# A change to a kernel

A Trainium2 kernel in raw Bass. Each change is traced through the code before it is run; then its result is given, and at the end why.

## The inputs

From the reference program:

~~~python
D_MODEL = 1024
BATCH = 1
SEQ = 2048
DEPTH = 2
DEC_BATCH = 8
DEC_SEQ = 8
PAST_LEN = 8192
PAGE_SIZE = 128
ATTN_HEADS = 8
KV_HEADS = 2
HEAD_DIM = 64
Q_PER_KV = ATTN_HEADS // KV_HEADS
ATTN_WIDTH = ATTN_HEADS * HEAD_DIM
KV_WIDTH = KV_HEADS * HEAD_DIM
WINDOW = 128
ROPE_THETA = 10000.0
HG_HEADS = 4
HG_DK = 128
HG_DV = 128
HG_KW = HG_HEADS * HG_DK
HG_VW = HG_HEADS * HG_DV
HG_CHUNK = 64
MIX_WIDTH = ATTN_WIDTH + HG_VW
IN_COLS = 2 * ATTN_WIDTH + 2 * KV_WIDTH + 2 * HG_KW + 2 * HG_VW
PLE_DIM = 256
DN_ALPHA = (2 * DEPTH) ** 0.25
DN_BETA = (8 * DEPTH) ** -0.25
NORM_EPS = 1e-5
NEG_INF = -1e30
kernel_name = 'hymba_swa_sink_hgrn2_deepnorm_decode_step'
_drawn_inputs = setup_inputs
def setup_inputs(seed: int = 0) -> dict:
    key = jax.random.key(seed)
    ks = jax.random.split(key, 20)
    cache_w = min(WINDOW, PAST_LEN)
    f32 = jnp.float32
    col_scale = jnp.concatenate([
        jnp.ones((ATTN_WIDTH + KV_WIDTH,), f32),
        jnp.full((KV_WIDTH,), DN_BETA, f32),
        jnp.ones((ATTN_WIDTH + 2 * HG_KW,), f32),
        jnp.full((HG_VW,), DN_BETA, f32),
        jnp.ones((HG_VW,), f32)])
    w_in = jax.random.normal(ks[7], (DEPTH, D_MODEL, IN_COLS), f32) * D_MODEL ** -0.5 * col_scale
    return {
        'x_prompt': jax.random.normal(ks[0], (BATCH, SEQ, D_MODEL), f32),
        'x_sample': jax.random.normal(ks[1], (DEC_BATCH, DEC_SEQ, D_MODEL), f32),
        'cache_k_win': jax.random.normal(ks[2], (DEPTH, DEC_BATCH, cache_w, KV_HEADS, HEAD_DIM), f32),
        'cache_v_win': jax.random.normal(ks[3], (DEPTH, DEC_BATCH, cache_w, KV_HEADS, HEAD_DIM), f32),
        'state_hgrn': 0.3 * jax.random.normal(ks[4], (DEPTH, DEC_BATCH, HG_HEADS, HG_DK, HG_DV), f32),
        'p_prompt': jax.random.normal(ks[5], (DEPTH, BATCH, SEQ, PLE_DIM), f32),
        'p_sample': jax.random.normal(ks[6], (DEPTH, DEC_BATCH, DEC_SEQ, PLE_DIM), f32),
        'w_in': w_in,
        'attn_sinks': 0.5 * jax.random.normal(ks[8], (DEPTH, ATTN_HEADS), f32),
        'attn_norm_g': 1.0 + 0.02 * jax.random.normal(ks[9], (DEPTH, ATTN_WIDTH), f32),
        'hg_lb_logits': 0.5 * jax.random.normal(ks[10], (DEPTH, HG_KW), f32),
        'hg_norm_g': 1.0 + 0.02 * jax.random.normal(ks[11], (DEPTH, HG_VW), f32),
        'w_out': jax.random.normal(ks[12], (DEPTH, MIX_WIDTH, D_MODEL), f32) * MIX_WIDTH ** -0.5 * DN_BETA,
        'ln_g': 1.0 + 0.02 * jax.random.normal(ks[13], (DEPTH, D_MODEL), f32),
        'ln_b': 0.02 * jax.random.normal(ks[14], (DEPTH, D_MODEL), f32),
        'w_ple_proj': jax.random.normal(ks[15], (DEPTH, PLE_DIM, D_MODEL), f32) * PLE_DIM ** -0.5,
        'w_ple_gate': jax.random.normal(ks[16], (DEPTH, D_MODEL, D_MODEL), f32) * D_MODEL ** -0.5,
    }
def setup_inputs(seed=0):
    import zlib
    import numpy as np
    out = dict(_drawn_inputs(seed))
    spreads = {}
    factors = {'attn_sinks': 8.0, 'attn_norm_g': 8.0, 'hg_norm_g': 8.0}
    for name, (base, spread) in spreads.items():
        noise = np.random.default_rng([zlib.crc32(name.encode()), seed]).standard_normal(out[name].shape)
        drawn = base * np.exp(spread * noise) if base else spread * noise
        out[name] = __import__('jax').numpy.asarray(drawn.astype(out[name].dtype))
    for name, factor in factors.items():
        out[name] = (out[name] * factor).astype(out[name].dtype)
    return out
~~~

## The kernel

This version passes the check below. Parts that the changes do not touch are left out, as marked.

~~~python
from contextlib import ExitStack
import numpy as np
import concourse.bass as bass
from concourse import mybir
F32 = mybir.dt.float32
F32R = mybir.dt.float32r
BF16 = mybir.dt.bfloat16
I32 = mybir.dt.int32
ALU = mybir.AluOpType
ACT = mybir.ActivationFunctionType
AX = mybir.AxisListType
P = 128
DEPTH = 2
D = 1024
KC = D // P
SEQ = 2048
DEC_BATCH, DEC_SEQ = 8, 8
DEC = DEC_BATCH * DEC_SEQ
NT = SEQ // P + 1
PAIRS = (NT - 1) // 2
# ... lines 21 to 26 left out
GH, DK = 4, 128
# ... lines 28 to 31 left out
PC = PLE // P
# ... lines 33 to 35 left out
SCALE = HD ** -0.5
TINY = 2.0 ** -60
LEVELS = (64, 32, 16, 8, 4, 2, 1)
NEAR = 32
# ... lines 40 to 47 stand in the diff
    level_mm level_prod level_sub level_took ln_in logf_done lsig_done m_high m_in m_split max_done
    late_done mix_ps mix_st0 mix_st1 ms_done nmax_done normed o_done pT_act pT_dve pT_ps p_high p_in
# ... lines 50 to 57 left out
    def __init__(self, sem, begun=0):
        self.sem, self.begun = sem, begun
    def at(self, value):
        return self.sem, value + self.begun
def following_phase(S, counts):
    return {n: Signal(signal.sem, signal.begun + counts.get(n, 0)) for n, signal in S.items()}
def wait(eng, signal, value):
    if not isinstance(value, int) or value > 0:
        eng.wait_ge(*signal.at(value))
# ... lines 67 to 81 left out
def counted(value, names):
    return {n: value for n in names.split()}
ATTENTION_COUNTS = {
    **counted(NT, "x_split x_high z_kv z_q z_g rope_mul rope_sum v_copied v_moved qkT_ps qkT_sb scores_done pv_done squared"),
    **counted(NT, "ms_done rstd_done scaled gate_done tanh_done gT_ps uT_out"),
    **counted(NT - 1, "attnT_done summed ssq_ps"),
# ... lines 88 to 94 stand in the diff
    **counted(NT, "x_split x_high z_q z_f z_g z_v zqf_sb qf_ps act_abs act_exp act_ln qT_sb lsig_done kx_done bounds_done gap_done"),
    **counted(NT, "gap_exp gap_ln logf_done sum_done sig_done gate_done k_exp v_copied khx_done ends_exp ends_prod near_done"),
# ... lines 97 to 109 stand in the diff
        self.chunks, self.arrived, self.counts, self.rows, self.gain = chunks, arrived, counts, rows, gain
        self.apart = apart
        if apart:
            self.sections = []
            with ExitStack() as space:
                for k, size in enumerate((apart, chunks - apart)):
                    shape = [P, size, cols]
                    with nc.sbuf_tensor(f"{name}_whole{k}", shape, F32) as whole:
# ... lines 118 to 123 left out
        with ExitStack() as space:
            self.low = space.enter_context(nc.sbuf_tensor(name + "_low", shape, F32R))
            self.high = space.enter_context(nc.sbuf_tensor(name + "_high", shape, F32R))
            self.beside = {n: space.enter_context(nc.sbuf_tensor(name + "_" + n, shape, dt)) for n, shape, dt in beside}
    def of(self, c):
        if not self.apart:
            return self.whole[:, c, :], self.low[:, c, :], self.high[:, c, :]
        section, c = (self.sections[0], c) if c < self.apart else (self.sections[1], c - self.apart)
        return [t[:, c, :] for t in section]
# ... lines 133 to 138 stand in the diff
    def round(self, act, S, layer, c):
        act.wait_ge(self.arrived[c], self.counts(c, layer))
        whole, _, high = self.of(c)
        act.activation(high, whole, ACT.Copy,
                       scale=1.0 if self.gain(c) is None else self.gain(c)).then_inc(S["w_high"].sem, 1)
    def remainder(self, eng, S, c):
        whole, low, high = self.of(c)
        high = high.bitcast(F32)
        split = S["w_split"].sem
        eng.wait_ge(*S["w_high"].at(c + 1))
        if self.gain(c) is None:
            eng.tensor_tensor(low, whole, high, ALU.subtract).then_inc(split, 1)
        else:
            eng.scalar_tensor_tensor(out=low, in0=whole, scalar=self.gain(c), in1=high, op0=ALU.mult,
                                     op1=ALU.subtract).then_inc(split, 1)
    def ready(self, pe, S, c):
        pe.wait_ge(*S["w_split"].at(c + 1))
# ... lines 156 to 166 left out
        self.layer, self.dram, self.S, self.weights = layer, dram, S, weights
# ... lines 168 to 172 left out
        S = self.S
        sp.dma_start(self.raw[n][:, :, :], self.dram["xT0" if self.layer == 0 else "xT1"][token_tile(n)])\
            .then_inc((S["x_in0"], S["x_in1"])[n].sem, 16)
    def split_high(self, act, n):
        S = self.S
        act.wait_ge(*(S["x_in0"], S["x_in1"])[n].at(16))
        if n == 0:
            for q in range(4):
                part = act.activation(quarter(self.xh[0][:, :, :], q), strided(self.raw[0][:, :, :], q), ACT.Copy)
        else:
            part = act.activation(self.xh[n][:, :, :], self.raw[n][:, :, :], ACT.Copy)
        part.then_inc(S["x_high"].sem, 1)
    def split_low(self, eng, n):
        S = self.S
# ... lines 187 to 195 left out
        S, w = self.S, self.weights
# ... lines 197 to 204 left out
        S, w = self.S, self.weights
# ... lines 206 to 210 left out
class OutputLead:
# ... lines 212 to 215 left out
            def sb(name, shape, dt=F32):
                return space.enter_context(nc.sbuf_tensor(f"o{layer}_" + name, shape, dt))
# ... lines 218 to 222 left out
            sb("between", [P, 24])
# ... lines 224 to 229 left out
        self.layer, self.dram, self.S, self.weights = layer, dram, S, weights
        raw1, high1, low1 = second
        self.raw, self.high, self.low = (self.mraw, raw1), (mh, high1), (ml, low1)
# ... lines 233 to 239 left out
        for to, name in ((self.ln_g, "ln_g"), (self.ln_b, "ln_b")):
            sp.dma_start(to[:, :], self.dram[name][self.layer].partition_broadcast(P)).then_inc(self.S["ln_in"].sem, 16)
    def split_high(self, act, n):
        act.wait_ge(*self.S["m_in"].at(16 * n + 16))
        wait(act, self.S["mix_ps"], n - 1)
        act.activation(self.high[n % 2][:, :, :], self.raw[n % 2][:, :, :], ACT.Copy).then_inc(self.S["m_high"].sem, 1)
# ... lines 246 to 249 left out
            .then_inc(self.S["m_split"].sem, 1)
# ... lines 251 to 257 left out
    def mix(self, pe, n, c):
# ... lines 259 to 265 stand in the diff
                                low[:, :, half], (c,), c == 0, c == KC - 1)
        if c == KC - 1:
            mm.then_inc(S["mix_ps"].sem, 1)
class AttentionLead:
    def __init__(self, layer, dram, S, weights):
        self.layer, self.dram, self.S, self.weights = layer, dram, S, weights
        self.xh, self.xl = weights.beside["xh0"], weights.beside["xl0"]
    def load(self, sp, first, last):
        self.weights.load(sp, self.dram, self.layer, first, last)
    def round(self, act, first, last):
        for c in range(first, last):
            self.weights.round(act, self.S, self.layer, c)
    def remainder(self, dve, first, last):
        for c in range(first, last):
            self.weights.remainder(dve, self.S, c)
    def split_high(self, act, turned):
        act.activation(self.xh[:, :, :].rearrange("p c t -> p (c t)"), turned[:, :], ACT.Copy).then_inc(self.S["x_high"].sem, 1)
    def split_low(self, dve, turned):
        dve.wait_ge(*self.S["x_high"].at(1))
# ... lines 285 to 291 stand in the diff
            return ctx.enter_context(nc.sbuf_tensor(f"a{layer}_" + name, shape, dt))
        def ps(name, cols):
            return ctx.enter_context(nc.psum_tensor(f"a{layer}_" + name, [P, cols], F32))
# ... lines 295 to 325 left out
        q_dec = qT[:, 0:2, :].rearrange("p a (b h t) -> p (a b) h t", h=4, t=DEC_SEQ)
# ... lines 327 to 334 stand in the diff
                sp.dma_start(xraw[k][:, :, :], dram["xT0" if layer == 0 else "xT1"][token_tile(n)])\
                        .then_inc((S["x_in0"], S["x_in1"])[k].sem, 16)
            def store_mix(j, k):
                n = 2 * j + k
                sp.wait_ge(*S["uT_out"].at(n + 1))
                for s in range(KV):
                    for e in range(2):
                        of, to = slice(HD * s, HD * s + HD), slice(HD * e, HD * e + HD)
# ... lines 343 to 349 left out
                sp.dma_start(to[:, :, :], table[:, :, :]).then_inc(S["tables_in"].sem, 16)
            for to, table in ((behind, dram["masks"][:, 1, 0:P]), (ahead, dram["masks"][:, 2, 0:P]),
                              (dec_rows, dram["masks"][:, 3, :])):
                sp.dma_start(to[:, :], table).then_inc(S["tables_in"].sem, 16)
# ... lines 354 to 365 left out
                sp.dma_start(vn[:, b, :], v[0][rows, :]).then_inc(S["vn_in"].sem, 16)
# ... lines 367 to 369 left out
            for c in range(4):
                for g in range(4):
                    b = 4 * (c % 2) + g
                    to = dram["regroup"][b * DEC_SEQ:(b + 1) * DEC_SEQ, (c // 2) * 256:(c // 2 + 1) * 256]
# ... lines 374 to 378 left out
# ... lines 379 to 389 stand in the diff
# ... lines 390 to 401 left out
# ... lines 402 to 407 stand in the diff
# ... lines 408 to 450 left out
        def _(act):
            def split_high(j, k):
                n = 2 * j + k
                act.wait_ge(*(S["x_in0"], S["x_in1"])[k].at(16 * j + 16))
                wait(act, S["z_g"], n - 1)
                act.activation(xh[k][:, :, :], xraw[k][:, :, :], ACT.Copy).then_inc(S["x_high"].sem, 1)
# ... lines 457 to 486 left out
            def exps(j, k):
                n = 2 * j + k
                for s in range(KV):
# ... lines 490 to 492 left out
                    for h in range(4 * s, 4 * s + 4):
                        act.activation(probs[:, h, :], scores[:, h, own], ACT.Exp, bias=nmax[:, h:h + 1],
                                       scale=SCALE, accum_out=rowsum[:, h:h + 1])
# ... lines 496 to 504 left out
            if layer == 0:
# ... lines 506 to 508 left out
                for c in range(KC):
                    weights.round(act, S, layer, c)
            split_high(0, 1)
# ... lines 512 to 521 stand in the diff
            act.activation(kcT[:, :, :], SC[:, 1024:2048], ACT.Copy).then_inc(S["kcT_sb"].sem, 1)
# ... lines 523 to 552 left out
            rest(j, 0)
# ... lines 554 to 562 stand in the diff
            rest(PAIRS - 1, 1)
# ... lines 564 to 574 left out
        def _(dve):
# ... lines 576 to 662 left out
            def gated(j, k):
# ... lines 664 to 667 left out
                dve.tensor_tensor(mixT[k][:, :, :].rearrange("p j t -> p (j t)"),
                                  attnT[:, :, :].rearrange("p j t -> p (j t)"), T[:, :], ALU.mult)\
# ... lines 670 to 675 stand in the diff
                dve.wait_ge(*prior["yT_st"].at(16 * NT))
            dve.tensor_scalar(nsink[:, :], C["sinks"][:, layer, :], -1.0, None, ALU.mult).then_inc(S["sink_done"].sem, 1)
# ... lines 678 to 690 left out
                                     op0=ALU.is_ge, op1=ALU.add).then_inc(S["masks_done"].sem, 1)
            dve.wait_ge(*S["masks_done"].at(1))
            dve.tensor_scalar(sides[:, 1, :], sides[:, 0, :], -1.0, 1.0, ALU.mult, ALU.add).then_inc(S["masks_done"].sem, 1)
# ... lines 694 to 715 left out
            dve.tensor_scalar(ms[:, :], ssq[:, :], 4.0 / AW, 4.0 * EPS, ALU.mult, ALU.add).then_inc(S["ms_done"].sem, 1)
            dve.wait_ge(*S["rstd_done"].at(1))
            dve.scalar_tensor_tensor(out=u[:, :], in0=attn[:, :], scalar=rstd[:, 0:1], in1=gate[0][:, :],
# ... lines 719 to 739 stand in the diff
# ... lines 740 to 906 left out
            def step(j, k):
                transpose_qk(j, k)
                z_kv(j + k, 1 - k)
                sum_squares(j - 1 + k, 1 - k)
                score(j, k)
                z_q(j + k, 1 - k)
                transpose_gate(j - 1 + k, 1 - k)
                z_g(j + k, 1 - k, 0)
                transpose_probs(j, k)
                z_g(j + k, 1 - k, 1)
                values(j, k)
# ... lines 918 to 951 left out
def recurrence_phase(nc, block, layer, C, dram, S, weights, following, first_part, lead, given, prior):
    wh, wl = weights.high, weights.low
    with ExitStack() as ctx:
        def sb(name, shape, dt=F32):
            return ctx.enter_context(nc.sbuf_tensor(f"r{layer}_" + name, shape, dt))
# ... lines 957 to 1001 left out
        def _(sp):
# ... lines 1003 to 1016 left out
            def store_state(b, k):
# ... lines 1018 to 1024 stand in the diff
            sp.wait_ge(*prior["mix_st0"].at(64 * (PAIRS + 1)))
            sp.wait_ge(*prior["mix_st1"].at(64 * PAIRS))
# ... lines 1027 to 1044 left out
                store_mix(n)
# ... lines 1046 to 1069 stand in the diff
            sp.wait_ge(*S["state_done"].at(NT))
            sp.dma_start(dram["sp"][layer].rearrange("h k v -> k h v"), state[:, :, :]).then_inc(sd_st[0].sem, 16)
            store_mix(NT - 1)
        @block.gpsimd
        def _(pool):
            def split_low(n, k):
                pool.wait_ge(*S["x_high"].at(n + 1))
                wait(pool, S["z_v"], n - 1)
                pool.tensor_tensor(xl[k][:, :, :], xraw[:, :, :], xh[k][:, :, :].bitcast(F32),
                                   ALU.subtract).then_inc(S["x_split"].sem, 1)
# ... lines 1080 to 1143 left out
        def _(act):
            def split_high(n, k):
                wait(act, S["x_in0"], 16 * n)
                wait(act, S["z_v"], n - 1)
                act.activation(xh[k][:, :, :], xraw[:, :, :], ACT.Copy).then_inc(S["x_high"].sem, 1)
# ... lines 1149 to 1177 left out
            def middle(n, levels, after=lambda l: None):
                for l, h in enumerate(levels):
                    act.wait_ge(*S["level_sub"].at(passed(n) + l + 1))
                    act.activation(E[l % 2][:, :], E[l % 2][:, :], ACT.Exp).then_inc(S["level_exp"].sem, 1)
                    if l == 5:
                        copy_uT(n - 1)
                    after(l)
                act.wait_ge(*S["khx_done"].at(n + 1))
                wait(act, S["o_done"], n)
                if first(n):
                    for j in range(2):
                        act.activation(dec_s[:, :, 4 * j:4 * j + 4], G[:, :, DEC_SEQ * j + DEC_SEQ - 1::32], ACT.Exp)
                else:
                    wait(act, S["state_done"], n)
                    act.activation(decay[:, :], G[:, :, P - 1], ACT.Exp)
                act.activation(kh[:, :, :], kh[:, :, :], ACT.Exp)
                act.activation(qG[:, :, :], G[:, :, :], ACT.Exp).then_inc(S["ends_exp"].sem, 1)
# ... lines 1195 to 1240 left out
            def step(n, k, last=False):
# ... lines 1242 to 1261 stand in the diff
            step(1, 1)
            step(2, 0)
            with act.Fori(2, PAIRS) as j:
                step(2 * j - 1, 1)
# ... lines 1266 to 1276 stand in the diff
            copy_khT(n)
            squares(n)
# ... lines 1279 to 1285 stand in the diff
                dve.scalar_tensor_tensor(out=lsig[:, :, :].rearrange("p a c -> p (a c)"), in0=FG[:, :], scalar=0.0,
                                         in1=expo[:, :, :].rearrange("p a c -> p (a c)"), op0=ALU.min,
                                         op1=ALU.subtract).then_inc(S["lsig_done"].sem, 1)
# ... lines 1289 to 1298 left out
                    dve.tensor_scalar(expo[:, 0, c], lsig[:, 0, c], C["log_rest"][:, g:g + 1], C["log_lb"][:, g:g + 1],
                                      ALU.add, ALU.min)
                    op = dve.tensor_scalar(expo[:, 1, c], lsig[:, 0, c], C["log_rest"][:, g:g + 1],
                                           C["log_lb"][:, g:g + 1], ALU.add, ALU.max)
# ... lines 1303 to 1309 stand in the diff
                wait(dve, S["ends_exp"], n)
# ... lines 1311 to 1342 left out
            def take_near(n, levels):
                dve.wait_ge(*S["level_took"].at(passed(n) + len(levels)))
# ... lines 1345 to 1351 stand in the diff
                    sample_rows(sample)
                NLEV = len(levels)
# ... lines 1354 to 1371 left out
                if first(n):
                    g8 = flat(G).rearrange("p (b t) -> p b t", t=DEC_SEQ)
                    dve.tensor_tensor(flat(kh).rearrange("p (b t) -> p b t", t=DEC_SEQ),
                                      g8[:, :, DEC_SEQ - 1:DEC_SEQ].to_broadcast([P, GW // DEC_SEQ, DEC_SEQ]), g8,
                                      ALU.subtract).then_inc(S["khx_done"].sem, 1)
                else:
                    wait(dve, S["khT_ps"], n)
# ... lines 1379 to 1386 stand in the diff
# ... lines 1387 to 1414 left out
            dve.tensor_copy(C["log_rest"][:, :], C["log_bounds"][:, layer, 1, :])
# ... lines 1416 to 1418 left out
            for g in range(GH):
                scan = dve.tensor_tensor_scan(G[:, g, :], resets[:, :, :].rearrange("p b t -> p (b t)"),
                                              lsig[:, 0, g * P:(g + 1) * P], 0.0, ALU.mult, ALU.add)
# ... lines 1422 to 1428 stand in the diff
            def step(n, k, sample=None):
                middle(n, k, LEVELS, sample=sample)
                front(n + 1, 1 - k)
# ... lines 1432 to 1435 left out
            with dve.Fori(6, PAIRS) as j:
# ... lines 1437 to 1451 stand in the diff
        def _(pe):
# ... lines 1453 to 1629 left out
            mm.then_inc(S["low_read"].sem, 1)
# ... lines 1631 to 1649 left out
# ... lines 1650 to 1676 stand in the diff
# ... lines 1677 to 1679 left out
def output_phase(nc, block, layer, C, dram, S, weights, lead, first_part, prior):
    more = layer < DEPTH - 1
    with ExitStack() as ctx:
        def ps(name):
            return ctx.enter_context(nc.psum_tensor(f"o{layer}_" + name, [P, D], F32))
        first = first_part
# ... lines 1686 to 1690 left out
        MX, HT, GT, PL = first_part.MX, first_part.HT, ps("GT"), ps("PL")
# ... lines 1692 to 1713 left out
            def step(n, k):
                load_row(n + 2)
                load_p(n + 2)
                store_y(n, k)
                load_m(n + 3)
                if not (isinstance(n, int) and n == 0):
                    store_yT(n - 1)
# ... lines 1721 to 1749 left out
                    .then_inc(S["m_split"].sem, 1)
# ... lines 1751 to 1771 left out
            def step(n, k):
                if not (isinstance(n, int) and n == 0):
                    split_m(n + 2, k)
                root(n + 1)
                affine(n + 1, 1 - k)
                split_p(n + 1)
# ... lines 1778 to 1787 left out
        def _(act):
# ... lines 1789 to 1791 left out
                act.activation(mh[k][:, :, :], mraw[:, :, :], ACT.Copy).then_inc(S["m_high"].sem, 1)
# ... lines 1793 to 1800 left out
            def gate_tanh(n):
                act.wait_ge(*S["gate_ps"].at(n + 1))
                wait(act, S["y_done"], n)
                act.activation(th[:, :], GT[:, :], ACT.Tanh, scale=0.5).then_inc(S["tanh_done"].sem, 1)
            def copy_yT(n):
                if not more:
                    return
# ... lines 1808 to 1818 stand in the diff
                    split_m(*split)
                if not (isinstance(n, int) and n == 0):
                    copy_yT(n - 1)
                gate_tanh(n)
                split_p(n + 1)
# ... lines 1824 to 1851 left out
        def _(dve):
# ... lines 1853 to 1877 left out
            def embed(n, k):
                dve.wait_ge(*S["tanh_done"].at(n + 1))
                dve.wait_ge(*S["ple_ps"].at(n + 1))
                dve.scalar_tensor_tensor(out=th[:, :], in0=th[:, :], scalar=1.0, in1=PL[:, :], op0=ALU.add,
                                         op1=ALU.mult).then_inc(S["blend"].sem, 1)
                dve.wait_ge(*S["blend"].at(n + 1))
                dve.scalar_tensor_tensor(out=hb[k][:, :], in0=th[:, :], scalar=0.5, in1=hb[k][:, :],
                                         op0=ALU.mult, op1=ALU.add).then_inc(S["y_done"].sem, 1)
# ... lines 1886 to 1896 stand in the diff
                norm(n + 1, 1 - k)
                embed(n, k)
# ... lines 1899 to 1913 left out
        def _(pe):
# ... lines 1915 to 1924 left out
            def mix(n, half, k):
                if half == 0:
                    pe.wait_ge(*S["m_high"].at(n + 1))
                    pe.wait_ge(*S["m_split"].at(n + 1))
                    wait(pe, S["h_sum"], 1 if isinstance(n, int) and n == 2 else n)
                mm = product((MX, halves[half]), mh[k], ml[k], mixing, KC)
                if half == 1:
                    mm.then_inc(S["mix_ps"].sem, 1)
# ... lines 1933 to 1964 left out
                t.then_inc(S["yT_ps"].sem, 1)
            def step(n, k, mixes=True):
                if mixes:
                    mix(n + 1, 0, 1 - k)
                turn_h(n, k)
                if mixes:
                    mix(n + 1, 1, 1 - k)
                if not (isinstance(n, int) and n == 0):
                    turn_y(n - 1, 1 - k)
                gate(n)
                ple(n)
# ... lines 1976 to 1978 left out
            product((MX, halves[1]), mh[0], ml[0], mixing, KC, 4, KC).then_inc(S["mix_ps"].sem, 1)
# ... lines 1980 to 1991 stand in the diff
# ... lines 1992 to 1999 left out
class Constants:
    def __init__(self, C, dram, S, sb):
        self.C, self.dram, self.S = C, dram, S
        self.logits, self.top, self.e = sb("logits", [P, DEPTH, GH]), sb("c_top", [P, GH]), sb("c_e", [P, DEPTH, GH])
        self.total, self.inverse, self.lb = sb("total", [P, GH]), sb("inverse", [P, GH]), sb("lb", [P, GH])
        self.rest, self.first = sb("rest", [P, GH]), sb("first", [P, GH])
        self.bounds, self.none = sb("bounds", [P, DEPTH, 2, GH]), sb("none", [P, DEPTH, GH])
        self.done = 0
    def load(self, act):
        C, dram, S = self.C, self.dram, self.S
        act.dma_start(C["ident"][:, :], dram["ident"][:, :]).then_inc(S["const_in"].sem, 16)
        act.dma_start(C["sinks"][:, :, :], dram["sinks"][:, :, :]).then_inc(S["const_in"].sem, 16)
        act.dma_start(self.logits[:, :, :], dram["logits"][:, :, :]).then_inc(S["const_in"].sem, 16)
    def load_masks(self, sp):
        C, dram, S = self.C, self.dram, self.S
# ... lines 2015 to 2020 left out
                .then_inc(S["gains_in"].sem, 16)
# ... lines 2022 to 2027 left out
        C = self.C
# ... lines 2029 to 2041 left out
        e, total, first, lb, rest = self.e, self.total, self.first, self.lb, self.rest
# ... lines 2043 to 2060 left out
    def excluded(self, dve):
        dve.wait_ge(*self.S["const_exp"].at(2))
        for i in range(DEPTH):
            to = self.C["log_bounds"][:, i, 0, :]
            self.op(dve, dve.tensor_tensor(to, to, self.none[:, i, :], ALU.add))
def program(nc, dram):
    with ExitStack() as ctx:
        def sb(name, shape, dt=F32):
            return ctx.enter_context(nc.sbuf_tensor(name, shape, dt))
        S = semaphores(nc, ctx, SEMAPHORES)
        C = dict(
            ident=sb("ident", [P, P]), identb=sb("identb", [P, P], BF16), diagonal=sb("diagonal", [P, NEAR], I32),
# ... lines 2073 to 2083 stand in the diff
            return dram["w_gate"][layer, c - KC] if c < 2 * KC else dram["w_proj"][layer, c - 2 * KC]
# ... lines 2085 to 2101 stand in the diff
        S_out = S
        with nc.Block() as block:
            for layer in range(DEPTH):
                S_rec = following_phase(S, ATTENTION_COUNTS)
                prior, S_out = S_out, following_phase(S_rec, RECURRENCE_COUNTS)
                S_next = following_phase(S_out, {**OUTPUT_COUNTS, "x_in0": -16})
# ... lines 2108 to 2114 stand in the diff
def shape_constants():
# ... lines 2116 to 2130 left out
    levels = np.zeros((P, len(LEVELS), P // 2), np.int32)
# ... lines 2132 to 2140 left out
        lead, cols = prompt.shape[:-2], prompt.shape[-1]
# ... lines 2142 to 2159 left out
        gains=np.concatenate([attn_norm_g, hg_norm_g], 1).reshape(DEPTH, KC, P).swapaxes(1, 2),
# ... lines 2161 to 2186 left out
~~~

## The check

Each version is built for the chip and then run in the instruction-level simulator with its race detector on. The run must end, and the outputs must be finite and agree with the reference within bounds. A version can fail by a data race, a semaphore race, a deadlock, NaN or inf, wrong values, a read of memory that it has not written, or a refusal by the build. The simulator fills memory that was never written with NaN and refuses most reads of bytes that still belong to an earlier tile. The race detector takes semaphore waits and drains, with what follows from them, as order. Queue order serves between TensorE's matmuls and transposes, except in the row-tile case below; on another engine it does not order a compute instruction's write after an earlier compute instruction's read, whatever the distance. It also counts as data races, when nothing orders them, two engines on one PSUM bank and 32-partition quadrant, reads included; two matmuls from different row tiles of one tiling mode into one bank and quadrant; and two Pool instructions in which different Q7 cores both read or both write the same 16 partitions, the cores being counted from each operand's start partition. A wait on an engine's compute instruction covers its earlier compute instructions. Most reads of SBUF or PSUM bytes last written under another tensor's name are refused, padding included.

## Change 1, to the kernel above

~~~diff
--- before.py
+++ after.py
@@ -40,8 +40,9 @@
 NEAR_LEVELS = (16, 8, 4, 2, 1)
 DEC_LEVELS = (4, 2, 1)
 UPDATES = 3
+PARTS = 2 * KC + PC
 SEMAPHORES = """
-    dec_sum passed low_read masks_done
+    dec_sum passed low_read masks_done part_in part_st
     A_done act_abs act_exp act_ln blend bounds_done kc_in centred const_dve const_exp const_in
     den_done diag_ps ends_exp ends_prod exp_done gains_in gap_done gap_exp gap_ln gate_done gate_ps
     hT_ps h_done h_high h_low h_sum k_exp kcT_ps kcT_sb khT_ps khT_sb khx_done kx_done level_exp
@@ -88,7 +89,7 @@
     **counted(KV * NT, "max_done nmax_done sinkd_done exp_done den_done rden_done pT_ps"),
     **counted(KV * (NT - 1), "folded divided unfolded"),
     **counted(1, "normed pT_act pT_dve pnT_sb kcT_ps kcT_sb zeroed sink_done"),
-    **counted(KC, "w_high w_split"), "masks_done": 2, "tables_in": 6 * 16, "kc_in": 16, "vn_in": 16 * (1 + DEC_BATCH),
+    "w_high": KC + PARTS, "w_split": KC + PARTS, "part_in": 16 * PARTS, "part_st": 32 * PARTS, "gains_in": 16, "masks_done": 2, "tables_in": 6 * 16, "kc_in": 16, "vn_in": 16 * (1 + DEC_BATCH),
     "win_st": 16 * (2 + 2 * DEC_BATCH + 2), "regrouped": 16 * 17, "mix_st0": 64 * (PAIRS + 1), "mix_st1": 64 * PAIRS,
     "x_in0": 16 * (PAIRS + 1), "x_in1": 16 * PAIRS}
 RECURRENCE_COUNTS = {
@@ -97,13 +98,13 @@
     **counted(NT, "A_done khT_ps khT_sb diag_ps o_done update_ps squared ms_done rstd_done normed u_done uT_ps uT_out state_done"),
     **counted(len(LEVELS) * (NT - 1) + len(DEC_LEVELS), "level_sub level_exp level_prod level_mm level_took"),
     **counted(DEC_BATCH, "rows_done sd_mm sd_done sd_read"), **counted(1, "dec_sum late_done low_read"), "zeroed": 3,
-    **counted(96, "sd_in0 sd_in1"), **counted(32, "sd_in2 sd_in3"), "sd_st0": 80, "sd_st1": 64, "gains_in": 16, "mix_st2": 16 * NT,
+    **counted(96, "sd_in0 sd_in1"), **counted(32, "sd_in2 sd_in3"), "sd_st0": 80, "sd_st1": 64, "mix_st2": 16 * NT,
     "x_in0": 16 * (NT - 1), "x_in1": 16, "w_high": KC, "w_split": KC}
 OUTPUT_COUNTS = {
     **counted(NT, "m_high m_split mix_ps p_high p_split h_sum stats_done var_done ve_done rstd_done centred scaled h_done hT_ps"),
     **counted(NT, "h_high h_low gate_ps tanh_done ple_ps blend y_done"),
     **counted(16 * NT, "m_in row_in p_in"), "ln_in": 32, "y_st0": 16 * (PAIRS + 1), "y_st1": 16 * PAIRS,
-    **counted(2 * KC + PC, "w_high w_split"), **counted(NT, "yT_ps yT_sb"), "yT_st": 16 * NT}
+    **counted(NT, "yT_ps yT_sb"), "yT_st": 16 * NT}
 class Weights:
     def __init__(self, nc, name, chunks, cols, arrived, counts, rows, gain=lambda c: None, beside=(), apart=0):
         shape = [P, chunks, cols]
@@ -133,6 +134,13 @@
     def parts(self, first, last):
         (_, low, high), start = (self.sections[0], 0) if last <= self.apart else (self.sections[1], self.apart)
         return high[:, first - start:last - start, :], low[:, first - start:last - start, :]
+    def load_parts(self, sp, dram, layer, first, last):
+        for c in range(first, last):
+            _, low, high = self.of(c)
+            for to, part in ((high, 0), (low, 1)):
+                sp.dma_start(to.bitcast(F32), dram["w_parts"][layer, part, c]).then_inc(self.arrived[c], 16)
+    def arrived_parts(self, pe, layer, c):
+        pe.wait_ge(self.arrived[c], self.counts(c, layer))
     def load(self, sp, dram, layer, first, last):
         for c in range(first, last):
             sp.dma_start(self.of(c)[0], self.rows(dram, layer, c)).then_inc(self.arrived[c], 16)
@@ -259,7 +267,7 @@
         S, w = self.S, self.weights
         pe.wait_ge(*S["m_high"].at(n + 1))
         pe.wait_ge(*S["m_split"].at(n + 1))
-        w.ready(pe, S, c)
+        w.arrived_parts(pe, self.layer, c)
         high, low = w.parts(0, KC)
         for half in (slice(0, 512), slice(512, 1024)):
             mm = split_products(pe, (self.MX, self.HT)[n][:, half], self.high[n], self.low[n], high[:, :, half],
@@ -285,7 +293,7 @@
         dve.tensor_tensor(self.xl[:, :, :].rearrange("p c t -> p (c t)"), turned[:, :],
                           self.xh[:, :, :].bitcast(F32).rearrange("p c t -> p (c t)"), ALU.subtract)\
             .then_inc(self.S["x_split"].sem, 1)
-def attention_phase(nc, block, layer, C, dram, S, weights, following, lead, given, prior):
+def attention_phase(nc, block, layer, C, dram, S, weights, following, lead, given, prior, parts):
     wh, wl = weights.high, weights.low
     with ExitStack() as ctx:
         def sb(name, shape, dt=F32):
@@ -327,8 +335,17 @@
         probs_dec = probs[:, :, :].rearrange("p (c s) t -> p c (s t)", s=2)
         pT_dec = pT[:, 0, 0:4, :]
         own, before = slice(P, 2 * P), slice(0, P)
+        part, part_high, part_low = (weights.beside[n] for n in ("part", "part_high", "part_low"))
         @block.sync
         def _(sp):
+            def load_part(c):
+                sp.dma_start(part[:, :], parts(dram, layer, c)).then_inc(S["part_in"].sem, 16)
+            def exchange_part(c):
+                sp.wait_ge(*S["w_split"].at(KC + c + 1))
+                for i, of in enumerate((part_high, part_low)):
+                    sp.dma_start(dram["w_parts"][layer, i, c], of[:, :].bitcast(F32)).then_inc(S["part_st"].sem, 16)
+                if c + 1 < PARTS:
+                    load_part(c + 1)
             def load_x(j, k):
                 n = 2 * j + k
                 wait(sp, S["x_split"], n - 1)
@@ -379,11 +396,16 @@
             sp.wait_ge(*S["uT_out"].at(1))
             for c in range(4):
                 sp.dma_start(dram["mixT"][NT - 1, :, c, :], mixT[0][:, c, :]).then_inc(S["mix_st0"].sem, 16)
-            with sp.Fori(1, PAIRS - 1) as j:
+            sp.dma_start(C["gains"][:, 0:KC, 0], dram["gains"][layer]).then_inc(S["gains_in"].sem, 16)
+            load_part(0)
+            for j in range(1, PAIRS - 1):
                 load_x(j + 1, 1)
+                exchange_part(3 * (j - 1))
                 store_mix(j - 1, 1)
                 load_x(j + 2, 0)
+                exchange_part(3 * (j - 1) + 1)
                 store_mix(j, 0)
+                exchange_part(3 * (j - 1) + 2)
             sp.wait_ge(*S["x_split"].at(NT))
             lead.load_x(sp, 0)
             store_mix(PAIRS - 2, 1)
@@ -402,6 +424,7 @@
             sp.wait_ge(*S["win_st"].at(16 * (2 + 2 * DEC_BATCH + 2)))
             sp.wait_ge(*S["mix_st0"].at(64 * (PAIRS + 1)))
             sp.wait_ge(*S["mix_st1"].at(64 * PAIRS))
+            sp.wait_ge(*S["part_st"].at(32 * PARTS))
         @block.gpsimd
         def _(pool):
             def split_low(j, k):
@@ -512,10 +535,17 @@
             gate_tanh(0, 0)
             copy_v(0, 0)
             move_v(0, 0)
-            def rest(j, k):
+            def high_part(c):
+                act.wait_ge(*S["gains_in"].at(16))
+                act.wait_ge(*S["part_in"].at(16 * c + 16))
+                wait(act, S["part_st"], 32 * c)
+                act.activation(part_high[:, :], part[:, :], ACT.Copy, scale=C["gains"][:, c, :]).then_inc(S["w_high"].sem, 1)
+            def rest(j, k, c=None):
                 exps(j, k)
                 copy_v(j + k, 1 - k)
                 gate_tanh(j + k, 1 - k)
+                if c is not None:
+                    high_part(c)
                 copy_attnT(j, k)
                 move_v(j + k, 1 - k)
             act.wait_ge(*S["kcT_ps"].at(1))
@@ -554,9 +584,11 @@
             with act.Fori(2, PAIRS) as j:
                 copy_qkT(j - 1, 1)
                 split_high(j, 1)
-                rest(j - 1, 1)
+                high_part(3 * j - 6)
+                rest(j - 1, 1, 3 * j - 5)
                 copy_qkT(j, 0)
                 split_high(j + 1, 0)
+                high_part(3 * j - 4)
                 rest(j, 0)
             copy_qkT(PAIRS - 1, 1)
             lead.split_high(act, 0)
@@ -670,6 +702,7 @@
                     .then_inc(S["uT_out"].sem, 1)
             if layer == 0:
                 given.prepare(dve)
+                dve.memset(C["gains"][:, KC:, :], 1.0)
             else:
                 dve.wait_ge(*prior["y_st0"].at(16 * (PAIRS + 1)))
                 dve.wait_ge(*prior["y_st1"].at(16 * PAIRS))
@@ -719,21 +752,30 @@
                                      op0=ALU.mult, op1=ALU.mult).then_inc(S["scaled"].sem, 1)
             unfold(0, 1)
             gates(1, 0)
-            def step(j, k):
+            def low_part(c):
+                dve.wait_ge(*S["w_high"].at(KC + c + 1))
+                dve.scalar_tensor_tensor(out=part_low[:, :], in0=part[:, :], scalar=C["gains"][:, c, :],
+                                         in1=part_high[:, :].bitcast(F32), op0=ALU.mult, op1=ALU.subtract)\
+                    .then_inc(S["w_split"].sem, 1)
+            def step(j, k, *chunks):
                 sum_squares(j - 1 + k, 1 - k)
                 row_max(j, k)
                 scale_gate(j - 1 + k, 1 - k)
+                for c in chunks[0:1]:
+                    low_part(c)
                 divide(j, k)
                 rope(j + k, 1 - k)
                 gated(j - 1 + k, 1 - k)
                 unfold(j, k)
                 gates(j + k, 1 - k)
+                for c in chunks[1:2]:
+                    low_part(c)
             step(1, 0)
-            step(1, 1)
-            step(2, 0)
+            step(1, 1, 0, 1)
+            step(2, 0, 2)
             with dve.Fori(3, PAIRS) as j:
-                step(j - 1, 1)
-                step(j, 0)
+                step(j - 1, 1, 3 * j - 6, 3 * j - 5)
+                step(j, 0, 3 * j - 4)
             step(PAIRS - 1, 1)
             sum_squares(PAIRS - 1, 1)
             following.remainder(dve, lead.S, 0)
@@ -1018,7 +1060,6 @@
                 sp.wait_ge(*S["sd_done"].at(b + 1))
                 sp.dma_start(dram["ss"][layer, b].rearrange("h k v -> k h v"), s_dec[k][:, :, :])\
                     .then_inc(sd_st[k].sem, 16)
-            sp.dma_start(C["gains"][:, :], dram["gains"][layer]).then_inc(S["gains_in"].sem, 16)
             for b in range(4):
                 load_state(b)
             load_x(2)
@@ -1046,24 +1087,24 @@
             sp.wait_ge(*S["x_split"].at(NT))
             for k in range(2):
                 sp.wait_ge(*sd_st[k].at(64))
-            sp.wait_ge(*S["gains_in"].at(16))
+            sp.wait_ge(*S["gains_in"].at(0))
             sp.wait_ge(*S["mix_st2"].at(16 * (NT - 3)))
             lead.load_m(sp, 0)
             sp.wait_ge(*S["z_v"].at(NT - 1))
             sp.wait_ge(*lead.S["m_in"].at(16))
             lead.load_m(sp, 1)
             sp.wait_ge(*S["low_read"].at(1))
-            following.load(sp, dram, layer, 0, KC)
+            following.load_parts(sp, dram, layer, 0, KC)
             store_mix(NT - 3)
             sp.wait_ge(*S["z_v"].at(NT))
-            following.load(sp, dram, layer, KC, KC + 2)
+            following.load_parts(sp, dram, layer, KC, KC + 2)
             sp.wait_ge(*S["qf_ps"].at(NT))
             sp.wait_ge(*S["sum_done"].at(NT))
             lead.load_row(sp)
             lead.load_p(sp)
             sp.wait_ge(*lead.S["m_split"].at(1))
             sp.dma_start(lead.mraw[:, :, :], lead.dram["mixT"][2]).then_inc(lead.S["m_in"].sem, 16)
-            following.load(sp, dram, layer, KC + 2, following.chunks)
+            following.load_parts(sp, dram, layer, KC + 2, following.chunks)
             store_mix(NT - 2)
             sp.wait_ge(*S["gate_done"].at(NT))
             lead.load_norm(sp)
@@ -1242,20 +1283,16 @@
                 def after(l):
                     if l == 1 and last:
                         lead.split_high(act, 0)
+                    elif l == 3 and last:
+                        lead.split_high(act, 1)
                     elif l == 1:
                         split_high(n + 2, k)
                     if l == 5:
                         copy_z(n + 1)
-                        if last:
-                            following.round(act, lead.S, layer, 0)
-                            following.round(act, lead.S, layer, 1)
                 middle(n, LEVELS, after)
                 front_log(n + 1)
                 gather(n)
                 copy_khT(n)
-                if last:
-                    following.round(act, lead.S, layer, 2)
-                    lead.split_high(act, 1)
                 front_exp(n + 1)
                 squares(n)
                 copy_v(n + 1)
@@ -1266,11 +1303,7 @@
                 step(2 * j, 0)
             n = NT - 1
             step(n - 1, 1, True)
-            following.round(act, lead.S, layer, 3)
-            def rounds(l):
-                if l < 4:
-                    following.round(act, lead.S, layer, l + 4)
-            middle(n, LEVELS, rounds)
+            middle(n, LEVELS)
             lead.split_p_high(act)
             lead.split_high(act, 2)
             gather(n)
@@ -1279,7 +1312,7 @@
             copy_uT(n)
         @block.vector
         def _(dve):
-            def front(n, k, between=lambda: None):
+            def front(n, k):
                 dve.wait_ge(*S["act_ln"].at(n + 1))
                 wait(dve, S["kx_done"], n)
                 wait(dve, S["gate_done"], n)
@@ -1303,7 +1336,6 @@
                 op.then_inc(S["bounds_done"].sem, 1)
                 dve.wait_ge(*S["bounds_done"].at(n + 1))
                 dve.tensor_tensor(expo[:, 0, :], expo[:, 0, :], expo[:, 1, :], ALU.subtract).then_inc(S["gap_done"].sem, 1)
-                between()
                 dve.wait_ge(*S["gap_ln"].at(n + 1))
                 dve.tensor_tensor(lsig[:, 0, :], expo[:, 1, :], expo[:, 0, :], ALU.add).then_inc(S["logf_done"].sem, 1)
                 dve.wait_ge(*S["logf_done"].at(n + 1))
@@ -1345,7 +1377,7 @@
                 wait_apart(dve, S["passed"], S["diag_ps"], n + 1)
                 dve.copy_predicated(near[:, :, :], C["diagonal"][:, :].unsqueeze(1).to_broadcast([P, GH, NEAR]),
                                     M[:, 0:GH * NEAR].rearrange("p (g t) -> p g t", g=GH)).then_inc(S["near_done"].sem, 1)
-            def middle(n, k, levels, after=lambda l: None, sample=None, taken_two=lambda: None):
+            def middle(n, k, levels, after=lambda l: None, sample=None):
                 second = isinstance(n, int) and n == 1
                 dve.wait_ge(*S["sum_done"].at(n + 1))
                 if sample is not None:
@@ -1379,8 +1411,6 @@
                     dve.tensor_tensor(kh[:, :, :], G[:, :, P - 1:P].to_broadcast([P, GH, P]), G[:, :, :],
                                       ALU.subtract).then_inc(S["khx_done"].sem, 1)
                 for l in range(NLEV - 3 if NLEV > 3 else 0, NLEV):
-                    if l == NLEV - 1:
-                        taken_two()
                     take_level(n, l, levels[l], min(l // 2 * 2 + 2, NLEV))
                 take_near(n, levels)
             def new_state(n):
@@ -1422,7 +1452,7 @@
             scan.then_inc(S["dec_sum"].sem, 1)
             dve.wait_ge(*S["dec_sum"].at(1))
             dve.wait_ge(*S["zeroed"].at(2))
-            dve.wait_ge(*S["gains_in"].at(16))
+            dve.wait_ge(*S["gains_in"].at(0))
             middle(0, 0, DEC_LEVELS)
             dve.sem_inc(S["state_done"].sem, 1)
             front(1, 1)
@@ -1437,15 +1467,8 @@
                 step(2 * j - 1, 1)
                 step(2 * j, 0)
             n = NT - 1
-            def first_two():
-                following.remainder(dve, lead.S, 0)
-                following.remainder(dve, lead.S, 1)
-            middle(n - 1, 1, LEVELS, taken_two=first_two)
-            front(n, 0, lambda: following.remainder(dve, lead.S, 2))
-            def remainders(l):
-                if l < 5:
-                    following.remainder(dve, lead.S, l + 3)
-            middle(n, 0, LEVELS, remainders)
+            step(n - 1, 1)
+            middle(n, 0, LEVELS)
             new_state(n)
             gated(n, 0)
         @block.tensor
@@ -1650,27 +1673,24 @@
             output_and_update(n - 1)
             pe.wait_ge(*S["qT_sb"].at(NT))
             pe.wait_ge(*S["kx_done"].at(NT))
-            for c in range(4):
+            for c in range(6):
                 lead.mix(pe, 0, c)
             level(n, 0, LEVELS[0])
             level(n, 1, LEVELS[1])
             transpose_u(n - 1)
-            lead.mix(pe, 0, 4)
-            lead.mix(pe, 0, 5)
+            lead.mix(pe, 0, 6)
+            lead.mix(pe, 0, 7)
             level(n, 2, LEVELS[2])
             level(n, 3, LEVELS[3])
-            lead.mix(pe, 0, 6)
-            lead.mix(pe, 0, 7)
+            for c in range(3):
+                lead.mix(pe, 1, c)
             pe.wait_ge(*S["gate_done"].at(NT))
             pe.wait_ge(*S["v_copied"].at(NT))
             level(n, 4, LEVELS[4])
             level(n, 5, LEVELS[5])
-            lead.mix(pe, 1, 0)
-            lead.mix(pe, 1, 1)
+            lead.mix(pe, 1, 3)
             level(n, 6, LEVELS[6])
             diagonal(n)
-            lead.mix(pe, 1, 2)
-            lead.mix(pe, 1, 3)
             transpose_kh(n)
             lead.mix(pe, 1, 4)
             output_and_update(n)
@@ -1808,11 +1828,7 @@
                 act.wait_ge(*S["yT_ps"].at(n + 1))
                 wait(act, S["yT_st"], 16 * n)
                 act.activation(yT[:, :, :], HT[:, :], ACT.Copy).then_inc(S["yT_sb"].sem, 1)
-            for c in range(KC, KC + 6):
-                weights.round(act, S, layer, c)
             high_h(0)
-            for c in range(KC + 6, weights.chunks):
-                weights.round(act, S, layer, c)
             def step(n, split=None):
                 high_h(n)
                 if split is not None:
@@ -1886,11 +1902,7 @@
             add_row(0, 0)
             norm(0, 0)
             add_row(1, 1, HT)
-            for c in range(KC, KC + 4):
-                weights.remainder(dve, S, c)
             low_h(0)
-            for c in range(KC + 4, weights.chunks):
-                weights.remainder(dve, S, c)
             def step(n, k):
                 low_h(n)
                 add_row(n + 1, 1 - k)
@@ -1980,12 +1992,13 @@
             pe.wait_ge(*S["h_high"].at(1))
             pe.wait_ge(*S["h_low"].at(1))
             for c in range(KC):
-                pe.wait_ge(*S["w_split"].at(KC + c + 1))
+                weights.arrived_parts(pe, layer, KC + c)
                 for half in halves:
                     mm = split_products(pe, GT[:, half], hh, hl, gating[0][:, :, half], gating[1][:, :, half], (c,),
                                         c == 0, c == KC - 1)
             mm.then_inc(S["gate_ps"].sem, 1)
-            pe.wait_ge(*S["w_split"].at(weights.chunks))
+            for c in range(2 * KC, weights.chunks):
+                weights.arrived_parts(pe, layer, c)
             ple(0)
             step(1, 1, False)
             with pe.Fori(1, PAIRS) as j:
@@ -2073,11 +2086,12 @@
             near=sb("near", [P, len(NEAR_LEVELS), NEAR // 2], I32), batch_rows=sb("batch_rows", [P, DEC_BATCH]),
             sinks=sb("sinks", [P, DEPTH, HEADS + 4]), neg_half=sb("neg_half", [P, GH]),
             log_bounds=sb("log_bounds", [P, DEPTH, 2, GH]), log_lb=sb("log_lb", [P, GH]),
-            log_rest=sb("log_rest", [P, GH]), gains=sb("gains", [P, KC]))
+            log_rest=sb("log_rest", [P, GH]), gains=sb("gains", [P, PARTS, 1]))
         given = Constants(C, dram, S, sb)
+        dram = {**dram, "w_parts": nc.dram_tensor("dram_w_parts", (DEPTH, 2, PARTS, P, D), F32, kind="Internal").ap()}
         arrived = [ctx.enter_context(nc.semaphore(f"w_arrived{c}")) for c in range(2 * KC + PC)]
         def count(phase):
-            return lambda c, layer: (layer * 48 + 16 * phase) if c < KC else (layer * 16 + 16)
+            return lambda c, layer: (layer * 64 + (16, 32, 64)[phase - 1]) if c < KC else (layer * 32 + 32)
         def output_rows(dram, layer, c):
             if c < KC:
                 return dram["w_out"][layer, c]
@@ -2085,17 +2099,18 @@
         x_parts = [(f"{n}{k}", [P, KC, P], F32R) for n in ("xh", "xl") for k in range(2)]
         x_whole = [(f"xraw{k}", [P, KC, P], F32) for k in range(2)]
         p_tiles = [("probs", [P, HEADS, P], F32), ("pT", [P, 2, HEADS, P], F32)]
+        part_tiles = [("part", [P, D], F32), ("part_high", [P, D], F32R), ("part_low", [P, D], F32R)]
         caches = [(n, [P, DEC_BATCH, KVW], F32) for n in ("kc", "vc", "kcT")]
         attention = Weights(nc, "w_attn", KC, A_COLS, arrived, count(1),
                             lambda dram, layer, c: dram["w_in"][layer, c, :, 0:A_COLS],
-                            beside=x_parts + x_whole + caches + p_tiles)
+                            beside=x_parts + x_whole + caches + p_tiles + part_tiles)
         recurrence = Weights(nc, "w_rec", KC, R_COLS, arrived, count(2),
                              lambda dram, layer, c: dram["w_in"][layer, c, :, A_COLS:A_COLS + R_COLS], beside=x_parts)
         with ExitStack() as space:
             space.enter_context(nc.sbuf_tensor("w_rec_and_xh", [P, 2 * KC * R_COLS + 2 * KC * P], F32))
             raw = [space.enter_context(nc.sbuf_tensor(f"w_rec_raw{k}", [P, KC, P], F32)) for k in range(2)]
         output = Weights(nc, "w_out", 2 * KC + PC, D, arrived, count(3), output_rows,
-                         lambda c: C["gains"][:, c:c + 1] if c < KC else None, apart=KC)
+                         apart=KC)
         second = (raw[1], recurrence.beside["xh1"], recurrence.beside["xl1"])
         sb("weights_space", [P, 2 * (2 * KC + PC) * D])
         S = following_phase(S, {"gains_in": 12 * 16})
@@ -2108,7 +2123,7 @@
                 lead_rec = RecurrenceLead(nc, layer, dram, S_rec, recurrence, [raw[1], raw[1]])
                 lead_out = OutputLead(nc, layer, dram, S_out, output, second)
                 lead_attn = AttentionLead(layer + 1, dram, S_next, attention)
-                attention_phase(nc, block, layer, C, dram, S, attention, recurrence, lead_rec, given, prior)
+                attention_phase(nc, block, layer, C, dram, S, attention, recurrence, lead_rec, given, prior, output_rows)
                 recurrence_phase(nc, block, layer, C, dram, S_rec, recurrence, output, lead_rec, lead_out, given, S)
                 output_phase(nc, block, layer, C, dram, S_out, output, lead_attn, lead_out, S_rec)
                 S = S_next
~~~

### Trace

1. Hunks in order.
- Names: `PARTS`, semaphores `part_in`, `part_st`.
- Attention counts: `w_high`/`w_split` become KC+PARTS, and `gains_in` moves in. Recurrence and output counts lose theirs.
- `load_parts`, `arrived_parts` are added. The output lead's `mix` waits on `arrived[c]`.
- Attention SP loads `part` and stores `part_high`/`part_low` to `w_parts`. ACT gets `high_part`, DVE `low_part`. An end wait on `part_st` is added, and `gains` gets a memset.
- Recurrence SP: three `load` calls become `load_parts`. ACT and DVE lose `following.round`/`remainder`, `lead.split_high(act, 1)` moves to l == 3, and PE's `lead.mix` calls are reordered.
- Output phase: rounds and remainders go, and PE waits on arrivals.
- Program: `gains` is [P,18,1], DRAM `w_parts` is added, counts change, `part_tiles` join the attention `beside`, and the output gain is dropped.

2. Counts. PARTS = 8+8+2 = 18 and PAIRS = 8. ACT `Fori(2, PAIRS)` runs j=2..7: j=2 gives chunks 0,1,2, j=4 gives 6,7,8, and j=7 gives 15,16,17. DVE gives 0,1 then 2, then j=3: 3,4,5 up to j=7: 15,16,17. SP j=1..6 exchanges 0..17. All three make 18. For c < KC, `arrived[c]` receives 16+16+32 = 64 a layer, matching `(16, 32, 64)`; other chunks receive 32. `w_high` per layer is 8+18 before the recurrence's 8. These agree.

3. Could the staging tiles race among themselves? `load_part(c+1)` follows `w_split` at KC+c+1, which DVE raises after waiting for `w_high`, so both reads of `part` are over. `high_part(c)` waits `part_st` ≥ 32c, which is every store issued so far. `low_part(c)` waits for `w_high` at KC+c+1 and inherits that. The Trainium skill's DMA page says only the full count means landed, and the count here is full. Inside the loop the rotation is ordered.

4. Does the exchange deadlock? SP j=1 issues `load_x(2, 1)` before `exchange_part(0)`, so ACT's `split_high(2, 1)` gets its 48 on `x_in1` and reaches `high_part(0)`. DVE `low_part(0)` sits after `scale_gate` in step(1,1), where ACT needs nothing later from DVE. `load_part(1)` follows at once and feeds `high_part(1)`. `load_x(3, 0)` precedes `exchange_part(1)`, feeding `split_high(3, 0)` before `high_part(2)`. The last trip has the same shape. No cycle shows in the printed lines.

5. Gains. The memset covers chunks 8..17 and the DMA covers 0..7. ACT first reads chunk 8 after `part_st` ≥ 256, which descends from DVE's low parts, after the memset. A [P,1] scalar at a loop-held index is new. The operand shape is legal for both engines; the Trainium skill does not say whether a register-held pointer address is refused. This remains a small build risk.

6. Where do the new tiles lie? `weights_space` is 2·18·1024·4 = 147456 bytes. The recurrence weights have low and high of 8·2048·4 = 65536 each, then xh0, xh1, xl0, xl1 of 4096 each: 147456 exactly. `w_rec_and_xh` confirms this: (32768+2048)·4 = 139264, the start of xl0; raw[1] begins at 143360 and is xl1. Attention: low and high 40960 each (81920), x tiles 16384, xraw 8192, caches 12288, probs and pT 12288, giving 131072. Then `part` is 131072..135168, `part_high` ..139264, `part_low` ..143360. It fits in 147456, but `part` is xh0, `part_high` is xh1 and `part_low` is xl0 of the recurrence. The allocation lines of the whole tile are left out; the sizes agree only if it shares bytes with low or high.

7. Do the recurrence lead's splits meet the last exchange? `lead.load_x(sp, 0)` comes after `exchange_part(17)`, hence after `w_split` for chunk 17. ACT's `lead.split_high(act, 0)` waits for that load, so overwriting `part` is ordered. The store of `part_low` for 17 was only issued, though. The waits on `part_st` are `32 * c`, at most 544, and SP's final 576. The lead's low split of x into xl0, issued off SP, follows `x_high`, which says nothing about that store. This is a write over bytes a DMA may still read. The lead's exact targets are in left-out lines, so a firmer case is worth having.

8. Output loads. Section 0 is 0..65536: its low and high fit the recurrence low region, and `low_read` guards them. Section 1 has 10 chunks: low 65536..106496, high 106496..147456. Previously SP wrote only the whole tile, and the high tile was written by ACT in the output phase: four remaining chunks after `high_h(0)`. Now `load_parts` writes `high` from SP in the recurrence phase.

9. Addresses of those highs: chunk KC+j is at 106496+4096j. For j=7 that is 135168..139264, which is xh1. For j=9 it is 143360..147456, which is xl1 and raw[1]. The program says `second = (raw[1], recurrence.beside["xh1"], recurrence.beside["xl1"])`, and the lead uses these as raw, high and low of mix tile 1.

10. What orders them? Before `following.load_parts(sp, dram, layer, KC + 2, following.chunks)` SP waits for `z_v`, `qf_ps`, `sum_done` at NT and `lead.S["m_split"].at(1)`. The last covers only tile 0's split. Tile 1 is written by `lead.split_high(act, 1)` and its low split, and read by PE `lead.mix(pe, 1, c)` for c = 0..4 and later. Those mixes end with `mix_ps` 2, which SP does not wait for. In these mixes PE waits `arrived_parts` only for chunk c < KC. So the DMA write into xh1 and xl1 has no order with ACT's write or PE's reads, on any schedule. Nothing in the removed rounds survives to supply it; PE's order does not bind a DMA.

11. Earlier chunks KC and KC+1 write high at 106496..114688, recurrence high weights, after `z_v` at NT. That looks like the last product, so they are harmless.

12. Weighing. Step 7 is probable and earliest (layer 0, end of attention). Step 10 is unordered on every schedule by the printed lines. Both are accesses to the same SBUF bytes with nothing between, which the detector should report before any output comparison. The remaining doubt is a build refusal of the dynamic scalar operand, or a name check firing first on tile 1's overwritten bytes. The forecast is a data race.

Verdict before the run: it fails with a data race (chance of passing: 4 in 100).

### Result

The version failed with a data race.

~~~text
RaceCondition: Single-core race (core 0)
WRITE(w_out_high1) without proper synchronization with prior op READ(w_rec_xh1) which is Pool instruction #368, but this WRITE is only synchronized with Pool instructions through #367. The current op is SDMA packets on HWDGE queue of SP (qSPDynamicHW) engines 0,1,2,3,4,5,6,7,8,9,10,11,12,13,14,15 (#312 on engine 0).
Prior Instruction I-3194 :  PL TensorTensor wait:S[m_high]>=2 out=[dt.float32r@w_rec_xl1_set:[[1024, 128], [1, 1024]]] in=[dt.float32@w_rec_raw1_set:[[1024, 128], [1, 1024]], dt.float32@w_rec_xh1_set:[[1024, 128], [1, 1024]]] op=AluOpType.subtract  update:S[m_split]++1
Current Instruction I-2879 :  SP DMACopy out=[dt.float32@w_out_high1_set+7168:[[10240, 128], [1, 1024]]] in=[dt.float32@dram_w_parts_set+1966080:[[1024, 128], [1, 1024]]] queue=qSPDynamicHW mode=Copy oob_is_err=True cce_op=AluOpType.bypass single_packet=False ant_dge_precooked=True  update:S[w_arrived15]+=16
~~~

## Trying a fix

Step 10: `w_out_high1` element 7168 is chunk KC+7, `w_arrived15`, over `w_rec_xh1`; Pool #368 reads that for `m_split` 2. SP waits only 1. The late loads must wait for `mix_ps` 2, whose PE products follow Pool's split; last in SP's stream, this wait holds up no recurrence store.

~~~diff
--- before.py
+++ after.py
@@ -1105,5 +1105,5 @@
             sp.wait_ge(*lead.S["m_split"].at(1))
             sp.dma_start(lead.mraw[:, :, :], lead.dram["mixT"][2]).then_inc(lead.S["m_in"].sem, 16)
-            following.load_parts(sp, dram, layer, KC + 2, following.chunks)
+            following.load_parts(sp, dram, layer, KC + 2, KC + 7)
             store_mix(NT - 2)
             sp.wait_ge(*S["gate_done"].at(NT))
@@ -1112,4 +1112,6 @@
             sp.dma_start(dram["sp"][layer].rearrange("h k v -> k h v"), state[:, :, :]).then_inc(sd_st[0].sem, 16)
             store_mix(NT - 1)
+            sp.wait_ge(*lead.S["mix_ps"].at(2))
+            following.load_parts(sp, dram, layer, KC + 7, following.chunks)
         @block.gpsimd
         def _(pool):
~~~

`mix_ps` 2 follows PE's last read of tile 1, and so ACT's and Pool's splits too; chunks 15 and 17 then land on finished bytes. Every chunk is still loaded once, so arrival counts stay. PE needs the moved chunks only in the first gate product, after the mixes, so no cycle is likely. Left-out output or layer 1 lines may hide a later race, which the first fault stopped the run from reaching. Chance of passing: 72 in 100.

The patched version passed the check.

The run confirms that the race is gone; the patched version was not run on a chip. The patch cures it but orders more than needed: chunk 16 and the three `low` parts also wait, so "The late loads must wait" holds for two `high` parts only, and that overlap is given up. "only in the first gate product" fits chunk 15; chunks 16 and 17 are awaited before `ple(0)`. Chunk 17's hold was not tested alone. That chunk 16 needs no hold is inferred from the addresses, and the calls of `lead.mix` for tile 1 after c = 4, the last of which raises `mix_ps` to 2, are in left-out lines.

## Why change 1 failed

The deciding rule comes from the message: a write needs a wait that covers another engine's earlier read of the same bytes. Before the change ACT wrote these `high` parts in the output phase, after `high_h(0)`, whose waits likely came after the tile 1 products. A chip is exposed too. The Trainium skill's overview says engines synchronize only through semaphores, so weights could replace the tile before Pool or PE reads it.

The trace in hindsight. The forecast was right. Step 10, with step 9's addresses, decided it.

Step 7 is false: "follows `x_high`, which says nothing about that store". ACT's `x_high` follows its wait for `lead.load_x`, issued after `exchange_part(17)` on SP's queue. Within one ring a later packet's write comes after an earlier packet's read, so that wait likely covers the store's reads, if both DMAs spread alike. The patched version keeps these lines and has no race there. Step 12's "Step 7 is probable and earliest" falls too.

Step 10's "no order with ACT's write" is likely false. ACT splits tile 1 at l == 3 before `front_log(n + 1)`, and SP's `sum_done` at NT likely follows that; some of these lines are left out. The unordered accesses are Pool's and PE's.

Step 11 rested on "looks like"; the patched version keeps those loads and has no race there. The result settles step 5's doubt: the build accepted the loop-held scalar.

To carry over. When a load is changed to write directly into a tile that another engine used to fill later, map each chunk to bytes and check that the write is ordered, directly or through other waits, after every read and write of the older tensors there. The first increment of a semaphore may cover only the first of their tiles.
